# A change to a kernel

A Trainium2 kernel in Tile for eight cores. Each change is traced through the code before it is run; then its result is given, and at the end why.

## The inputs

From the reference program:

~~~python
D_MODEL = 1024
BATCH = 1
SEQ = 4096
DEPTH = 1
CTX_LEN = 256
GRID_W = 64
D_HYENA = D_MODEL // 2
D_RNN = D_MODEL // 2
D_MIX = D_HYENA + D_RNN
RNN_HEADS = 8
RNN_BLOCK = D_RNN // RNN_HEADS
D_IN = 4 * D_HYENA + 2 * D_RNN
HYENA_SHORT = 3
RNN_CONV = 4
FILTER_EMB = 33
FILTER_BANDS = (FILTER_EMB - 1) // 2
FILTER_HIDDEN = 64
FILTER_TARGET = 1e-2
FAST_DECAY = 0.3
SLOW_DECAY = 1.5
RG_C = 8.0
EPS = 1e-6
kernel_name = "hyena_rglru_hybrid_dit_block"
~~~

The reference program's inputs, by name, type and shape, before any split over the cores:

~~~text
x: bfloat16 [1, 4096, 1024]
c: bfloat16 [1, 1024]
ctx: bfloat16 [1, 256, 1024]
c_ctx: bfloat16 [1024]
w_mod: bfloat16 [1, 1024, 3072]
b_mod: bfloat16 [1, 3072]
norm_g: bfloat16 [1, 1024]
w_in: bfloat16 [1, 1024, 3072]
hy_conv_w: bfloat16 [1, 3, 1536]
hy_conv_b: bfloat16 [1, 1536]
f_w1: bfloat16 [1, 33, 64]
f_b1: bfloat16 [1, 64]
f_w2: bfloat16 [1, 64, 64]
f_b2: bfloat16 [1, 64]
f_w3: bfloat16 [1, 64, 64]
f_b3: bfloat16 [1, 64]
f_w4: bfloat16 [1, 64, 1024]
f_freq: bfloat16 [1, 3, 64]
hy_bias: bfloat16 [1, 512]
rg_conv_w: bfloat16 [1, 4, 512]
rg_conv_b: bfloat16 [1, 512]
rg_wa: bfloat16 [1, 2, 8, 64, 64]
rg_ba: bfloat16 [1, 2, 512]
rg_wx: bfloat16 [1, 2, 8, 64, 64]
rg_bx: bfloat16 [1, 2, 512]
rg_lam: bfloat16 [1, 2, 512]
br_norm_h: bfloat16 [1, 512]
br_norm_r: bfloat16 [1, 512]
w_out: bfloat16 [1, 1024, 1024]
final_g: bfloat16 [1024]
~~~

## The kernel

This version passes the check below. Parts that the changes do not touch are left out, as marked.

~~~python
import math
import ml_dtypes
import numpy as np
from concourse import bass, mybir
from concourse.libnrt import (
    TRN2_NUM_CORES_PER_NODE,
    PhysicalAddress,
    get_dma_mask_from_physical,
    logical_to_physical_core_id,
)
from concourse.kernels.custom_comms.operand import DstId, remote_transfer
A = mybir.ActivationFunctionType
OP = mybir.AluOpType
BF = mybir.dt.bfloat16
# ... lines 15 to 17 left out
GROUPS = [list(range(8))]
# ... lines 19 to 31 left out
def fourier_constants():
# ... lines 33 to 49 left out
    gl = np.concatenate(
# ... lines 51 to 70 left out
    return dft1, gl, inv1, m
def filter_constants():
# ... lines 73 to 81 left out
    zt = z.T.reshape(33, 64, 8, 8).transpose(2, 0, 3, 1).reshape(8, 33, 512)
# ... lines 83 to 86 left out
def position_constants():
# ... lines 88 to 92 left out
    for r in range(8):
        for j, tok in enumerate((r * 512 - 2, r * 512 - 1, r * 512 + 512)):
            if 0 <= tok < 4096:
                halo[r, j, :512] = emb[tok // 64]
                halo[r, j, 512:] = emb[tok % 64]
# ... lines 98 to 101 left out
def kernel(tc, ins, outs):
    nc = tc.nc
    out = outs[0]
    V, S, P, T, D = nc.vector, nc.scalar, nc.gpsimd, nc.tensor, nc.sync
    def const(arr, name, dt=NP_BF):
        return nc.inline_tensor(np.ascontiguousarray(arr.astype(dt)), name=name)
    dft1, gl, inv1, mfin = fourier_constants()
# ... lines 109 to 111 left out
    d_gl = const(gl, "k_gl")
# ... lines 113 to 117 left out
    d_col = const(colemb, "k_col")
# ... lines 119 to 121 left out
    d_sel = const(sel, "k_sel")
    d_id = const(np.eye(128), "k_id")
    from contextlib import ExitStack
    with ExitStack() as es:
        sb = es.enter_context(tc.sbuf_pool(name="sb", bufs=1))
        tp = es.enter_context(tc.sbuf_pool(name="tp", bufs=2))
        pp = es.enter_context(tc.psum_pool(name="pp", bufs=2))
        pw = es.enter_context(tc.psum_pool(name="pw", bufs=4))
        def st(shape, dt, name, tag=None):
            return sb.tile(shape, dt, name=name, tag=tag or name)
        def wps(shape=(128, 512), dt=F32, name="wps"):
            return pw.tile(list(shape), dt, name=name, tag="w")
        def pps(shape=(128, 1024), dt=F32, name="pps"):
            return pp.tile(list(shape), dt, name=name, tag="p")
        E = mybir.EngineType
        man = tc.manual_schedule(engines={E.PE, E.Activation, E.DVE, E.Pool, E.SP})
        man.__enter__()
        moda = st([128, 8, 6], F32, "moda")
# ... lines 140 to 147 stand in the diff
        sel8 = tp.tile([8, 4, 128], BF, name="sel8", tag="qt", bufs=4)
        pos_c = st([128, 512], BF, "pos_c")
# ... lines 150 to 162 stand in the diff
        mask = st([128, 8, 3], F32, "mask")
        lrow = ((pid + 7) % 8) * 512 + 510
        rrow = ((pid + 1) % 8) * 512
# ... lines 166 to 172 stand in the diff
        D.dma_start(out=mask[:], in_=d_mask[bass.ds(pid, 1), :, :].rearrange("o p (k j) -> (o p) k j", j=3))
        w_in = ins["w_in"][0].rearrange("(k p) n -> p k n", p=128)
        wg = {}
        def load_group(name, col, tag):
            wg[name] = st([128, 8, 512], BF, "wg_" + name, tag=tag)
            for h in range(4):
                D.dma_start(out=wg[name][:, 2 * h : 2 * h + 2, :], in_=w_in[:, 2 * h : 2 * h + 2, col : col + 512])
        load_group("xr", 2048, "wga")
        cf = st([6, 64], BF, "cf")
        w1b = st([33, 64], BF, "w1b")
        w23b = st([64, 2, 64], BF, "w23b")
        zt_sb = st([33, 512], F32, "zt_sb")
        cnb = st([5, 128], BF, "cnb")
        par = st([20, 512], BF, "par")
        wab = st([128, 2, 128], BF, "wab")
        w4 = st([64, 2, 64], BF, "w4")
        pid_p = P.partition_id()
        P.dma_start(out=w1b[:], in_=ins["f_w1"][0])
        P.dma_start(out=zt_sb[:], in_=d_zt[bass.ds(pid_p, 1), :, :].rearrange("o j t -> (o j) t"))
        P.dma_start(out=cf[3:6, :], in_=ins["f_freq"][0])
        for j, nm in enumerate(("f_b1", "f_b2", "f_b3")):
            P.dma_start(out=cf[j : j + 1, :], in_=ins[nm][0:1, :])
        D.dma_start(out=par[0:9, :], in_=ins["hy_conv_w"][0].rearrange("k (g c) -> (k g) c", c=512))
        D.dma_start(out=par[9:12, :], in_=ins["hy_conv_b"][0].rearrange("(g c) -> g c", c=512))
        D.dma_start(out=par[12:16, :], in_=ins["rg_conv_w"][0])
        D.dma_start(out=par[16:17, :], in_=ins["rg_conv_b"][0:1])
        D.dma_start(out=par[17:18, :], in_=ins["hy_bias"][0:1])
        D.dma_start(out=par[18:19, :], in_=ins["br_norm_h"][0:1])
        D.dma_start(out=par[19:20, :], in_=ins["br_norm_r"][0:1])
        load_group("zr", 2560, "wgd")
        for h in range(2):
            D.dma_start(out=cnb[0:4, h * 64 : (h + 1) * 64], in_=ins["rg_conv_w"][0, :, bass.ds(pid * 64, 64)])
            D.dma_start(out=cnb[4:5, h * 64 : (h + 1) * 64], in_=ins["rg_conv_b"][0:1, bass.ds(pid * 64, 64)])
        ctx_sb = tp.tile([128, 2, 1024], BF, name="ctx_sb", tag="posr", bufs=1)
        wctx = st([128, 8, 2, 64], BF, "wctx", tag="wctx")
        for i in range(2):
            D.dma_start(out=ctx_sb[:, i, :], in_=ins["ctx"][0, i * 128 : (i + 1) * 128, :])
        for h in range(2):
            D.dma_start(out=wctx[:, :, h, :], in_=w_in[:, :, bass.ds(pid * 64 + 2048, 64)])
        V.memset(wab[:], 0.0)
        for j, nm in enumerate(("rg_wa", "rg_wx")):
            for d in range(2):
                D.dma_start(out=wab[d * 64 : (d + 1) * 64, j, d * 64 : (d + 1) * 64], in_=ins[nm][0, d, 0])
        load_group("v", 1024, "wgb")
        load_group("x1", 512, "wgc")
        D.dma_start(
            out=w4[:], in_=ins["f_w4"][0].rearrange("j (d c) -> j d c", d=2)[:, :, bass.ds(pid * 64, 64)]
        )
        win = st([128, 64, 64], BF, "win", tag="kf0")
        for h in range(4):
            D.dma_start(
# ... lines 224 to 226 left out
        inv_sb = st([128, 3, 64], BF, "inv_sb")
        D.dma_start(out=dft_sb[:], in_=d_dft1[:, :, :])
        D.dma_start(out=inv_sb[:], in_=d_inv1[:, :, :])
        load_group("x0", 0, "wga")
        load_group("zh", 1536, "wgd")
        gl_sb = st([128, 64, 128], BF, "gl_sb", tag="gl")
        for h in range(8):
            D.dma_start(out=gl_sb[:, h * 8 : h * 8 + 8, :], in_=d_gl[:, h * 8 : h * 8 + 8, :])
        fgb = st([128, 1024], BF, "fgb", tag="ph")
        D.dma_start(out=fgb[:], in_=ins["final_g"][:].unsqueeze(0).broadcast_to([128, 1024]))
        epst = st([128, 5], F32, "epst")
        V.memset(epst[:, 0:1], EPS)
        V.memset(epst[:, 1:2], math.exp(-1.0))
        V.memset(epst[:, 2:4], -0.5)
        V.memset(epst[:, 4:5], 0.25)
        ones = st([128, 1], BF, "ones")
        V.memset(ones[:], 1.0)
        onesb = st([128, 128], BF, "onesb")
        V.memset(onesb[:], 1.0)
        onesf = st([128, 1], F32, "onesf")
        V.memset(onesf[:], 1.0)
        def rsqrt(dst, mean):
            n, w = dst.shape[0], dst.shape[1]
# ... lines 250 to 259 stand in the diff
        sst = st([128, 8], F32, "sst")
        rst = st([128, 8], F32, "rst")
        def x_sum(i):
            V.tensor_tensor(out=xl[:, i, 0:512], in0=pos_ps[i][:], in1=x_sb[:, i, 0:512], op=OP.add)
            (P if i < 2 else V).tensor_tensor(out=xl[:, i, 512:1024], in0=x_sb[:, i, 512:1024], in1=pos_c[:], op=OP.add)
            S.activation(junk[:], xl[:, i, :], A.Square, scale=1.0 / 32, accum_out=sst[:, i : i + 1])
        def x_norm(i):
            V.tensor_scalar(out=xn[i][:], in0=xl[:, i, :], scalar1=rst[:, i : i + 1], scalar2=None, op0=OP.mult)
        w1f = st([33, 64], F32, "w1f")
        w23f = st([64, 2, 64], F32, "w23f")
        cfs = st([64, 6], F32, "cfs")
        fq = st([64, 3], F32, "fq")
        def mlp_prep():
            cfp = wps([64, 16], BF, "cfp")
            T.transpose(cfp[:, 0:6], cf[:], ident[0:6, 0:6])
            V.tensor_copy(cfs[:], cfp[:, 0:6])
            V.tensor_scalar(out=fq[:], in0=cfs[:, 3:6], scalar1=1.0 / (2 * math.pi), scalar2=None, op0=OP.mult)
        mlp = [zt_sb, None, None]
        mlp_ps = {}
        def mlp_mm(lay):
            lhs = w1f[:] if lay == 0 else w23f[:, lay - 1, :]
            mlp_ps[lay] = wps([64, 512], F32, "fps")
            T.matmul(mlp_ps[lay][:], lhsT=lhs, rhs=mlp[lay][:], start=True, stop=True)
        fus = {}
        def mlp_red(lay):
            fu = fus[lay] = tp.tile([64, 512], F32, name="fu", tag="sqt", bufs=4)
            fn = tp.tile([64, 512], F32, name="fn", tag="sqt", bufs=4)
            V.tensor_scalar(out=fu[:], in0=mlp_ps[lay][:], scalar1=cfs[:, lay : lay + 1], scalar2=fq[:, lay : lay + 1], op0=OP.add, op1=OP.mult)
            V.tensor_scalar(out=fn[:], in0=fu[:], scalar1=MAGIC, scalar2=MAGIC, op0=OP.add, op1=OP.subtract)
            V.tensor_tensor(out=fu[:], in0=fu[:], in1=fn[:], op=OP.subtract)
        def mlp_sin(lay):
            if lay < 2:
                mlp[lay + 1] = tp.tile([64, 512], F32, name="hcur", tag="qt", bufs=4)
                S.activation(mlp[lay + 1][:], fus[lay][:], A.Sin, scale=6.283185)
            else:
                mlp.append(st([64, 512], BF, "hl", tag="par"))
                S.activation(mlp[3][:], fus[lay][:], A.Sin, scale=6.283185)
        xt = [pps([128, 4, 512], BF, f"xt{g}") for g in range(2)]
        def x_transpose(i):
            for k in range(8):
                T.transpose(
                    xt[k // 4][:, k % 4, i * 128 : (i + 1) * 128], xn[i][:, k * 128 : (k + 1) * 128], ident[:]
                )
        pos_ps = []
        for i in range(4):
            pos_ps.append(wps(name="pos_ps"))
            T.matmul(pos_ps[i][:], lhsT=sel8[:, i, :], rhs=row8[:], start=True, stop=True)
        def h_sum():
            V.tensor_tensor(out=xh[:], in0=xh[:], in1=ph[:], op=OP.add)
            S.activation(junk[0:3], xh[:], A.Square, scale=1.0 / 32, accum_out=sst[0:3, 4:5])
        mps = wps([128, 3, 2], F32, "mps")
# ... lines 311 to 335 stand in the diff
        x_norm(2)
        x_norm(3)
        x_transpose(2)
        x_transpose(3)
        rsqrt(rst[0:3, 4:5], sst[0:3, 4:5])
        V.tensor_scalar(out=xh[:], in0=xh[:], scalar1=rst[0:3, 4:5], scalar2=None, op0=OP.mult)
        xth = wps([128, 8, 4], BF, "xth")
        for k in range(8):
            T.transpose(xth[:, k, 0:3], xh[:, k * 128 : (k + 1) * 128], ident[0:3, 0:3])
        mlp_mm(0)
        cc.wait_inc(cc.sems[0], n, acquire=[moda[:]])
        mod_cc.__exit__(None, None, None)
        mod = moda[:].rearrange("p r (j v) -> p (r j) v", v=2)
        modf = moda[:].rearrange("p r f -> p (r f)")
        gsc = st([128, 2, 8], F32, "gsc")
        for v in range(2):
            V.scalar_tensor_tensor(
                out=gsc[:, v, :], in0=mod[:, 8:16, v], scalar=1.0, in1=cn[:, 0:8], op0=OP.add, op1=OP.mult
# ... lines 354 to 357 left out
        def xm_half(g):
            cols = slice(g * 256, g * 256 + 256)
            dcol = slice(g * 256 + 2, g * 256 + 258)
            for k in range(8):
                src = xt[k // 4][:, k % 4, cols]
                if k < 4:
                    V.tensor_scalar(
                        out=xm[:, k, dcol], in0=src, scalar1=gsc[:, 0, k : k + 1], scalar2=shift(k, 0), op0=OP.mult, op1=OP.add
                    )
                else:
                    S.activation(xm[:, k, dcol], src, A.Identity, bias=shift(k, 0), scale=gsc[:, 0, k : k + 1])
        xm_half(0)
        xhm = st([128, 8, 3], F32, "xhm")
        V.tensor_tensor(out=xhm[:], in0=xth[:, :, 0:3], in1=gsc[:, 0, :].unsqueeze(2).broadcast_to([128, 8, 3]), op=OP.mult)
        V.tensor_tensor(out=xhm[:], in0=xhm[:], in1=mod[:, 0:8, 0].unsqueeze(2).broadcast_to([128, 8, 3]), op=OP.add)
        V.tensor_tensor(out=xm[:, :, 0:2], in0=xhm[:, :, 0:2], in1=mask[:, :, 0:2], op=OP.mult)
        V.tensor_tensor(out=xm[:, :, 514:515], in0=xhm[:, :, 2:3], in1=mask[:, :, 2:3], op=OP.mult)
        xm_half(1)
        mlp_prep()
        parp = wps([128, 4, 20], BF, "parp")
        for t in range(4):
            T.transpose(parp[:, t, :], par[:, t::4], ident[0:20, 0:20])
        prm = st([128, 4, 20], F32, "prm")
        V.tensor_copy(prm[:], parp[:])
        P.dma_start(out=w23b[:, 0, :], in_=ins["f_w2"][0])
        P.dma_start(out=w23b[:, 1, :], in_=ins["f_w3"][0])
        for j, nm in enumerate(("rg_ba", "rg_bx", "rg_lam")):
            P.dma_start(out=cnr[j : j + 1, :], in_=ins[nm][0].rearrange("d c -> (d c)").unsqueeze(0))
        def pr(t, j):
            return prm[:, t, j : j + 1]
        chain = st([128, 2, 64, 64], BF, "chain")
        hall = chain[0:64, 0]
        xc2 = st([128, 4096], BF, "xc2")
        xu = st([64, 64, 64], BF, "xu", tag="xy")
        at = st([128, 4096], F32, "at")
        it = xc2
        hh = None
        def proj(name, t, halo=True):
            ps = pps(name="prj")
            for k in range(8):
                lhs = wg[name][:, k, t::4]
                if halo:
                    T.matmul(ps[:, 0:512], lhsT=lhs, rhs=xm[:, k, 0:512], start=k == 0, stop=k == 7)
                    T.matmul(ps[:, 512:515], lhsT=lhs, rhs=xm[:, k, 512:515], start=k == 0, stop=k == 7)
                else:
                    T.matmul(ps[:, 0:512], lhsT=lhs, rhs=xm[:, k, 2:514], start=k == 0, stop=k == 7)
            return ps
        def conv(ps, t, taps, bias, center, dst):
            acc = tp.tile([128, 512], F32, name="cacc", tag="sqt", bufs=4)
# ... lines 407 to 442 left out
        def ctx_proj():
# ... lines 444 to 454 left out
            for j in range(1, 4):
                for lo_, hi_ in ((0, 128),) if j < 3 else ((0, 64), (64, 128)):
                    dst = cxa[:] if j < 3 else (xcc[lo_:hi_, :] if lo_ == 0 else xcc[lo_:hi_, ::-1])
# ... lines 458 to 468 left out
        def gates(xc, width, a_t, ix_o):
            tix = tp.tile([128, 512], BF, name="tix", tag="vt", bufs=3)[:, 0:width]
            for j, dst in ((0, a_t), (1, tix)):
                ps = wps([128, 512], F32, "gps")
# ... lines 473 to 486 left out
        def rnn_scan(m):
            V.tensor_tensor_scan(
                out=hh[:, ch_sl(m)], data0=at[:, ch_sl(m)], data1=it[:, ch_sl(m)],
                initial=h0[:, 0:1] if m == 0 else hh[:, m * 512 - 1 : m * 512], op0=OP.mult, op1=OP.add,
            )
        def evac(dst, src, eng):
            if eng == "a":
                S.copy(dst, src)
            else:
                V.tensor_copy(dst, src)
        def fb_batch(b):
            ps = wps([128, 8, 64], F32, "fbp")
            for j in range(8):
                n2 = b * 8 + j
                for h in range(2):
                    T.matmul(ps[h * 64 : (h + 1) * 64, j, :], lhsT=hall[:, n2, :], rhs=w4[:, h, :], start=True, stop=True)
            V.tensor_tensor(
                out=fb[:, :, b * 8 : b * 8 + 8], in0=ps[:].rearrange("p j c -> p c j"), in1=win[:, :, b * 8 : b * 8 + 8], op=OP.mult
            )
# ... lines 506 to 512 left out
        def l1_done():
            l1ps = wps([64, 1], F32, "l1ps")
            T.matmul(l1ps[:], lhsT=l1p[:], rhs=onesf[:], start=True, stop=True)
            V.reciprocal(linv[:], l1ps[:])
            V.tensor_scalar(out=linv[:], in0=linv[:], scalar1=2.0 / 8192, scalar2=None, op0=OP.mult)
        def s1_batch(dst, src, kp, mats, b, eng):
            ps = wps([128, 8, 64], F32, "s1p")
            for j in range(8):
                for h in range(2):
                    T.matmul(
                        ps[h * 64 : (h + 1) * 64, j, :], lhsT=src[0:kp, b * 8 + j, :], rhs=dft_sb[0:kp, mats[h], :],
                        start=True, stop=True,
                    )
            evac(dst[:, :, b * 8 : b * 8 + 8], ps[:].rearrange("p j k -> p k j"), eng)
        def k_batch(r, b, eng):
            ps = wps([128, 8, 64], F32, "kp")
            for j in range(8):
                k1 = b * 8 + j
                for h in range(2):
                    T.matmul(
                        ps[h * 64 : (h + 1) * 64, j, :], lhsT=gl_sb[:, k1, r * 64 : (r + 1) * 64], rhs=chain[:, r, k1, :],
                        start=True, stop=True,
                    )
            evac(kri[r][:, :, b * 8 : b * 8 + 8], ps[:].rearrange("p k c -> p c k"), eng)
# ... lines 537 to 539 left out
        zs = {}
        def zr_tile(t):
            ps = proj("zr", t, halo=False)
# ... lines 543 to 547 left out
        def zh_tile(t):
            ps = proj("zh", t, halo=False)
            if t == 0:
                zs["zh"] = st([128, 4, 512], BF, "zhs", tag="xcs")
            S.copy(zs["zh"][:, t, :], ps[:, 0:512])
        def zh_silu(t):
            z = zs["zh"][:, t, :]
            S.activation(z, z, A.Silu)
        def zh_gate(t):
            z = zs["zh"][:, t, :]
            V.tensor_scalar(out=z, in0=z, scalar1=pr(t, 18), scalar2=None, op0=OP.mult)
            P.tensor_tensor(out=z, in0=z, in1=x0s[:, t, :], op=OP.mult)
        with tc.collective(replica_groups=GROUPS, shared_outs=[chain[:], xc2[:], xu[:]], sems=9) as cc:
            def xr_tile(t):
                ps = proj("xr", t)
                conv(ps, t, [(0, 12), (1, 13), (3, 15)], 16, (2, 14), xcs[:, t, :])
                return cc.remote_dma_broadcast_einops(
                    xc2[t:64:4, :], xcs[:, t, :], remote_sem=cc.sems[1 + t],
                    rearrange="R (S q) n -> S q (R n)", sizes=dict(q=16),
# ... lines 567 to 585 left out
            nh = cc.remote_dma_broadcast_einops(
                hall.rearrange("p (r a) b -> p r (a b)", r=8), mlp[3][:], remote_sem=cc.sems[0], repeat="R p f -> S p R f"
# ... lines 588 to 591 left out
            gbc = st([128, 1024], BF, "gbc", tag="zt_sb")
            for s_ in range(4):
                cc.wait_inc(cc.sems[1 + s_], n, acquire=[xc2[:]])
            for m in range(4):
                P.tensor_copy(
                    xc2[64:128, m * 1024 : (m + 1) * 1024], xc2[0:64, (3 - m) * 1024 : (4 - m) * 1024][:, ::-1]
                )
            cc.wait_inc(cc.sems[0], nh, acquire=[chain[:]])
            fb = st([128, 64, 64], BF, "fb", tag="kf1")
            for i in range(12):
# ... lines 602 to 604 left out
                elif i % 2 == 0:
                    vt = tp.tile([128, 512], BF, name="vt", tag="vv", bufs=2)
                    hconv(proj("v", t), t, 2, vt[:])
                else:
                    xt1 = tp.tile([128, 512], BF, name="xt1", tag="xt1", bufs=1)
                    hconv(proj("x1", t), t, 1, xt1[:])
                    P.tensor_tensor(out=us[:, t, :], in0=vt[:], in1=xt1[:], op=OP.mult)
                    nu = cc.remote_dma_broadcast_einops(
                        xu[:, t::4, :], us[:, t, :].rearrange("p (j n) -> p j n", j=8), remote_sem=cc.sems[5 + t],
                        rearrange="R (S q) j n -> S (R j) q n", sizes=dict(q=16),
                    )
                if i == 0:
                    ctx_transpose(1)
                    S.activation(lt[:, 2:3], lt[:, 1:2], A.Ln, bias=1.0)
                    V.tensor_tensor(out=nsp[:], in0=lt[:, 2:3], in1=lt[:, 3:4], op=OP.add)
                    V.tensor_scalar(out=nsp[:], in0=nsp[:], scalar1=-4.0, scalar2=None, op0=OP.mult)
                if i == 1:
# ... lines 622 to 628 stand in the diff
                if i == 11:
                    for h in range(2):
                        gps = wps(name="gps2")
                        for k in range(4):
                            T.matmul(gps[:, k * 128 : (k + 1) * 128], lhsT=onesb[:], rhs=gdiag[:, 4 * h + k, :], start=True, stop=True)
                        S.copy(gbc[:, h * 512 : (h + 1) * 512], gps[:])
                if 3 <= i < 11:
                    m = i - 3
# ... lines 637 to 645 stand in the diff
                        s1_batch(chain[:, 1], fb, 128, (2, 3), b, "a" if b % 2 else "v")
                    l1_part(t)
            for t in range(4):
                cc.wait_inc(cc.sems[5 + t], nu, acquire=[xu[:]])
        wo = [None, None]
        def load_wo(b, tag):
            wo[b] = st([128, 4, 1024], BF, f"wo{b}", tag=tag)
            for t in range(4):
                D.dma_start(out=wo[b][:, t, :], in_=ins["w_out"][0, b * 512 + t : b * 512 + 512 : 4])
        def scale_wo(b, t):
            P.tensor_tensor(out=wo[b][:, t, :], in0=wo[b][:, t, :], in1=gbc[:], op=OP.mult)
        load_wo(1, "wga")
        hh = st([128, 4096], BF, "hh")
        rnn_b(cs[:], ci[:])
# ... lines 660 to 706 stand in the diff
            yrs = {}
            def yr_tile(t, eng):
                yr = tp.tile([128, 512], BF, name="yr", tag=("vv", "vv", "xt1", "cxa")[t], bufs=(2, 2, 1, 1)[t])
                eng.tensor_tensor(out=yr[:], in0=hf[:, 0, t, :], in1=hf[:, 1, t, ::-1], op=OP.add)
                eng.tensor_tensor(out=zr[:, t, :], in0=zr[:, t, :], in1=yr[:], op=OP.mult)
                yrs[t] = yr
            def yr_square(t):
                S.activation(hf[:, 1, t, :], yrs[t][:], A.Square, scale=512**-0.5)
            def z_batch(b):
                ps = wps([128, 8, 64], F32, "zp")
                for j in range(8):
# ... lines 718 to 733 stand in the diff
                if i not in pbs:
                    pbs[i] = pps(name="pb")
                out_half(i, 1, pbs[i], halves)
            def rec_add(i):
                for n_ in range(2):
                    V.scalar_tensor_tensor(
# ... lines 740 to 780 stand in the diff
                    T.matmul(ssr[:, i : i + 1], lhsT=hf[:, 1, t, i * 128 : (i + 1) * 128], rhs=ones[:], start=t == 0, stop=t == 3)
# ... lines 782 to 788 stand in the diff
                    n2 = b * 8 + j
                    T.matmul(ps[:, j, :], lhsT=zc[:, n2, :], rhs=m_sb[:, n2, :], start=True, stop=True)
                dst = yc[:, :, b * 8 : b * 8 + 8]
                src = ps[:].rearrange("p j n -> p n j")
                if b % 2 == 0:
                    S.activation(dst, src, A.Copy, scale=linv[:, 0:1])
                else:
                    V.tensor_scalar(out=dst, in0=src, scalar1=linv[:, 0:1], scalar2=None, op0=OP.mult)
            tot = 0
            for t in range(4):
                tot += cc.remote_dma_broadcast_einops(
# ... lines 800 to 826 stand in the diff
            fs2 = {}
            ssh = {}
            def stage_a(i):
                tok = slice(i * 128, (i + 1) * 128)
                V.tensor_tensor(out=yh[:, :, tok], in0=yh[:, :, tok], in1=us[:, :, tok], op=OP.add)
# ... lines 832 to 843 stand in the diff
                fs2[i] = tp.tile([128, 3], F32, name="fs2", tag="fs2", bufs=2)
                V.reciprocal(rs[:, i, 0:1], rs[:, i, 0:1])
# ... lines 846 to 852 stand in the diff
                V.tensor_scalar(out=fs2[i][:, 2:3], in0=fs2[i][:, 0:1], scalar1=EPS, scalar2=None, op0=OP.add)
                S.activation(frs[:, i : i + 1], fs2[i][:, 1:2], A.Sqrt, bias=fs2[i][:, 2:3])
            def stage_d(i):
                V.reciprocal(frs[:, i : i + 1], frs[:, i : i + 1])
                S.activation(fin[i][:, 512:1024], o1[i][1][:], A.Copy, scale=frs[:, i : i + 1])
                V.scalar_tensor_tensor(
                    out=fin[i][:, 0:512], in0=o1[i][0][:], scalar=frs[:, i : i + 1], in1=fgb[:, 0:512], op0=OP.mult, op1=OP.mult
                )
                V.tensor_tensor(out=fin[i][:, 512:1024], in0=fin[i][:, 512:1024], in1=fgb[:, 512:1024], op=OP.mult)
            stage_a(0)
            stage_r(0)
            stage_a(1)
            for i in range(4):
                stage_b(i)
                stage_c(i)
                if i < 2:
                    stage_a(i + 2)
# ... lines 870 to 875 stand in the diff
                def phys(q):
                    return logical_to_physical_core_id(first + q, arm.node_id_4, trn_type="TRN2")
                if r:
# ... lines 879 to 896 stand in the diff
            def own(i):
                D.dma_start(out=out[0, i * 128 : (i + 1) * 128, :], in_=fin[i][:])
            own(0)
# ... lines 900 to 906 stand in the diff
~~~

## The check

Each version is built for the chip and then run in the instruction-level simulator with its race detector on. The run must end, and the outputs must be finite and agree with the reference within bounds. A version can fail by a data race, a semaphore race, a deadlock, NaN or inf, wrong values, a read of memory that it has not written, or a refusal by the build. The simulator fills memory that was never written with NaN and refuses most reads of bytes that still belong to an earlier tile. Tile gives a tile its slot at its first write; tiles of one tag take their slots in the order in which the code first writes them, while other ready work may be reordered; a deadlock over slots is found when the kernel is built.

## Change 1, to the kernel above

~~~diff
--- before.py
+++ after.py
@@ -140,8 +140,7 @@
         mod_cc = tc.collective(replica_groups=GROUPS, shared_outs=[moda[:]], sems=1)
         cc = mod_cc.__enter__()
         ident = st([128, 128], BF, "ident")
-        cc2 = st([16, 128], BF, "cc2")
-        cna = st([11, 128], BF, "cna")
+        cc2 = st([27, 128], BF, "cc2")
         cnr = st([3, 128], BF, "cnr")
         x_sb = st([128, 4, 1024], BF, "x_sb")
         row8 = tp.tile([8, 512], BF, name="row8", tag="qt", bufs=4)
@@ -150,13 +149,13 @@
         wm = st([128, 8, 384], BF, "wm", tag="gl")
         w_mod = ins["w_mod"][0].rearrange("(k p) n -> p k n", p=128)
         D.dma_start(out=wm[:, 0:4, :], in_=w_mod[:, 0:4, :])
-        S.dma_start(out=sel8[:], in_=d_sel[:, :, :])
         S.dma_start(out=cc2[0:8, :], in_=ins["c"][0].rearrange("(k p) -> k p", p=128))
         S.dma_start(out=cc2[8:16, :], in_=ins["c_ctx"].rearrange("(k p) -> k p", p=128))
-        S.dma_start(out=cna[0:8, :], in_=ins["norm_g"][0].rearrange("(k p) -> k p", p=128))
-        S.dma_start(out=cna[8:11, :], in_=ins["b_mod"][0].rearrange("(k p) -> k p", p=128))
+        S.dma_start(out=cc2[16:24, :], in_=ins["norm_g"][0].rearrange("(k p) -> k p", p=128))
+        S.dma_start(out=cc2[24:27, :], in_=ins["b_mod"][0].rearrange("(k p) -> k p", p=128))
         S.dma_start(out=ident[:], in_=d_id[:, :])
-        S.dma_start(out=pos_c[:], in_=d_col[:, :])
+        S.dma_start(out=wm[:, 4:8, :], in_=w_mod[:, 4:8, :])
+        S.dma_start(out=sel8[:], in_=d_sel[:, :, :])
         pid = D.partition_id()
         xh = st([3, 1024], BF, "xh")
         ph = st([3, 1024], BF, "ph")
@@ -166,7 +165,8 @@
         D.dma_start(out=row8[:], in_=d_row[bass.ds(pid * 8, 8), :])
         for i in range(4):
             D.dma_start(out=x_sb[:, i, :], in_=ins["x"][0, bass.ds(pid * 512 + i * 128, 128), :])
-        D.dma_start(out=wm[:, 4:8, :], in_=w_mod[:, 4:8, :])
+            if i == 0:
+                D.dma_start(out=pos_c[:], in_=d_col[:, :])
         D.dma_start(out=xh[0:2, :], in_=ins["x"][0, bass.ds(lrow, 2), :])
         D.dma_start(out=xh[2:3, :], in_=ins["x"][0, bass.ds(rrow, 1), :])
         D.dma_start(out=ph[:], in_=d_hpos[bass.ds(pid, 1), :, :].rearrange("o j n -> (o j) n"))
@@ -250,10 +250,10 @@
             tmp = tp.tile([128, 2], F32, name="rs_tmp", tag="rs_tmp")
             V.tensor_scalar(out=tmp[0:n, 0:w], in0=mean, scalar1=EPS, scalar2=None, op0=OP.add)
             P.tensor_tensor(out=dst, in0=tmp[0:n, 0:w], in1=epst[0:n, 2 : 2 + w], op=OP.pow)
-        cnp = wps([128, 16], BF, "cnp")
-        T.transpose(cnp[:], cc2[:], ident[0:16, 0:16])
+        cnp = wps([128, 28], BF, "cnp")
+        T.transpose(cnp[:, 0:27], cc2[:], ident[0:27, 0:27])
         sc = st([128, 8, 2], BF, "sc")
-        S.activation(sc[:].rearrange("p k v -> p v k"), cnp[:].rearrange("p (v k) -> p v k", v=2), A.Silu)
+        S.activation(sc[:].rearrange("p k v -> p v k"), cnp[:, 0:16].rearrange("p (v k) -> p v k", v=2), A.Silu)
         xl = x_sb
         xn = [tp.tile([128, 1024], BF, name="xn", tag="xn", bufs=4) for _ in range(4)]
         junk = st([128, 1024], BF, "junk0", tag="junk")
@@ -311,25 +311,23 @@
         for j in range(3):
             for k in range(8):
                 T.matmul(mps[:, j, :], lhsT=wm[:, k, j * 128 : (j + 1) * 128], rhs=sc[:, k, :], start=k == 0, stop=k == 7)
-        cnq = wps([128, 16], BF, "cnq")
-        T.transpose(cnq[:, 0:11], cna[:], ident[0:11, 0:11])
         x_sum(0)
-        x_sum(1)
-        x_sum(2)
-        V.tensor_copy(w1f[:], w1b[:])
-        x_sum(3)
         cn = st([128, 11], F32, "cn")
-        V.tensor_copy(cn[:], cnq[:, 0:11])
+        V.tensor_copy(cn[:], cnp[:, 16:27])
         modl = st([128, 3, 2], F32, "modl")
         for v in range(2):
             V.tensor_tensor(out=modl[:, :, v], in0=mps[:, :, v], in1=cn[:, 8:11], op=OP.add)
         n = cc.remote_dma_broadcast_einops(
             moda[:], modl[:].rearrange("p j v -> p (j v)"), remote_sem=cc.sems[0], repeat="R p f -> S p R f"
         )
+        x_sum(1)
+        x_sum(2)
+        V.tensor_copy(w1f[:], w1b[:])
+        x_sum(3)
+        h_sum()
         rsqrt(rst[:, 0:2], sst[:, 0:2])
         x_norm(0)
         x_norm(1)
-        h_sum()
         x_transpose(0)
         x_transpose(1)
         rsqrt(rst[:, 2:4], sst[:, 2:4])
@@ -622,7 +620,7 @@
                     ctx_proj()
                     for k in range(8):
                         P.tensor_scalar(out=gdiag[:, k, :], in0=ident[:], scalar1=shift(16 + k, 0), scalar2=None, op0=OP.mult)
-                if i == 2:
+                if i == 3:
                     gates(xcc[:], 256, ca[:], ci[:])
                     cs = tp.tile([128, 256], F32, name="cs", tag="cxa", bufs=1)
                     rnn_a(ca[:], cs[:])
@@ -637,9 +635,9 @@
                     gates(xc2[:, ch_sl(m)], 512, at[:, ch_sl(m)], xc2[:, ch_sl(m)])
                     q_m[m] = tp.tile([128, 512], F32, name="q_t", tag="xn" if m < 4 else "qt", bufs=4)
                     rnn_a(at[:, ch_sl(m)], q_m[m][:])
-                if 2 <= i < 8:
-                    fb_batch(i - 2)
-                if i in (6, 7):
+                if 3 <= i < 8:
+                    fb_batch(i - 3)
+                if 5 <= i < 8:
                     fb_batch(i)
                 if i >= 8:
                     for b in (2 * t, 2 * t + 1):
@@ -660,47 +658,72 @@
         ch = tp.tile([128, 256], F32, name="ch", tag="cxa", bufs=1)
         hf = st([128, 2, 4, 512], BF, "hf", tag="wgb")
         yh = tp.tile([128, 4, 512], BF, name="yh", tag="posr", bufs=1)
+        back = tc.collective(replica_groups=GROUPS, shared_outs=[hf[:], yh[:]], sems=2)
+        cc = back.__enter__()
         au = st([128, 64, 64], BF, "au", tag="wgc")
-        kri = [st([128, 64, 64], BF, f"k{r}", tag=f"kf{r}") for r in range(2)]
         for b in range(8):
             rnn_b(q_m[b][:], it[:, ch_sl(b)])
-            s1_batch(chain[:, 0], fb, 128, (0, 1), b, "v" if b < 2 else "a")
-            if b == 2:
+            s1_batch(au[:], xu[:], 64, (0, 1), b, "a")
+            s1_batch(chain[:, 0], fb, 128, (0, 1), b, "v" if b < 3 else "a")
+            if b == 1:
                 V.tensor_tensor_scan(out=ch[:], data0=ca[:], data1=ci[:], initial=0.0, op0=OP.mult, op1=OP.add)
                 V.tensor_copy(h0[:], ch[:, 255:256])
-            if b >= 2 and b % 2 == 1:
+            if b >= 2:
+                rnn_scan(b - 2)
+            if b >= 3 and b % 2 == 1:
                 zh_tile(b // 2 - 1)
-            if b >= 3:
-                rnn_scan(b - 3)
         zh_tile(3)
-        for b in range(8):
-            k_batch(1, b, "a")
-            if b < 3:
-                rnn_scan(b + 5)
-            k_batch(0, b, "a" if b < 4 else "v")
-            if b % 2:
-                scale_wo(1, b // 2)
-        back = tc.collective(replica_groups=GROUPS, shared_outs=[hf[:], yh[:]], sems=2)
-        cc = back.__enter__()
+        ubs = st([128, 8, 64, 8], BF, "ubs", tag="xy")
+        pr12 = [st([128, 64, 64], BF, f"pr{r}", tag=f"kf{r}") for r in range(2)]
+        def u_batch(b):
+            ps = wps([128, 8, 64], F32, "up")
+            for j in range(8):
+                k1 = b * 8 + j
+                T.matmul(ps[:, j, :], lhsT=gl_sb[:, k1, :], rhs=au[:, k1, :], start=True, stop=True)
+            S.copy(ubs[:, b], ps[:].rearrange("p k c -> p c k"))
+        def p_batch(r, b):
+            ps = wps([128, 8, 64], F32, "kp")
+            for j in range(8):
+                k1 = b * 8 + j
+                for h in range(2):
+                    T.matmul(
+                        ps[h * 64 : (h + 1) * 64, j, :], lhsT=gl_sb[:, k1, r * 64 : (r + 1) * 64], rhs=chain[:, r, k1, :],
+                        start=True, stop=True,
+                    )
+            V.tensor_tensor(
+                out=pr12[r][:, :, b * 8 : b * 8 + 8], in0=ps[:].rearrange("p k c -> p c k"), in1=ubs[:, b], op=OP.mult
+            )
+        u_batch(0)
+        u_batch(1)
+        rnn_scan(6)
+        rnn_scan(7)
         tot = 0
         for t in range(4):
-            for d in range(2):
-                tot += cc.remote_dma_broadcast_einops(
-                    hf[:, d, t, :],
-                    hh[t:64:4, :] if d == 0 else hh[64 + t : 128 : 4, :].rearrange("q (s n) -> q s n", n=512)[:, ::-1, :],
-                    remote_sem=cc.sems[0],
-                    rearrange="R q (S n) -> S (R q) n" if d == 0 else "R q S n -> S (R q) n", sizes=dict(n=512),
-                )
+            scale_wo(1, t)
+            if t == 1:
+                for t_ in range(4):
+                    for d in range(2):
+                        tot += cc.remote_dma_broadcast_einops(
+                            hf[:, d, t_, :],
+                            hh[t_:64:4, :] if d == 0 else hh[64 + t_ : 128 : 4, :].rearrange("q (s n) -> q s n", n=512)[:, ::-1, :],
+                            remote_sem=cc.sems[0],
+                            rearrange="R q (S n) -> S (R q) n" if d == 0 else "R q S n -> S (R q) n", sizes=dict(n=512),
+                        )
         for b in range(8):
-            s1_batch(au[:], xu[:], 64, (0, 1), b, "v" if b % 2 else "a")
-        m_sb = st([128, 64, 64], BF, "m_sb", tag="xy")
+            if b < 6:
+                u_batch(b + 2)
+            p_batch(1, b)
+            p_batch(0, b)
+            if b == 3:
+                l1_done()
+        load_wo(0, "wgc")
+        m_sb = st([128, 64, 64], BF, "m_sb", tag="gl")
         for h in range(4):
             D.dma_start(out=m_sb[:, h * 16 : h * 16 + 16, :], in_=d_m[:, h * 16 : h * 16 + 16, :])
         yc = st([64, 64, 64], BF, "yc", tag="at")
         o1 = [[tp.tile([128, 512], F32, name="o1", tag=tg, bufs=4) for tg in ("qt", "sqt")] for _ in range(4)]
         rs = st([128, 4, 2], F32, "rs")
         if True:
-            pr12 = chain
             zr = zs["zr"]
             zc = st([128, 64, 64], BF, "zc", tag="xm")
             cc.wait_inc(cc.sems[0], tot, acquire=[hf[:]])
@@ -718,16 +741,16 @@
                     c = b * 8 + j
                     for h in range(2):
                         o = ps[h * 64 : (h + 1) * 64, j, :]
-                        T.matmul(o, lhsT=pr12[:, 0, c, :], rhs=inv_sb[:, h, :], start=True, stop=False)
-                        T.matmul(o, lhsT=pr12[:, 1, c, :], rhs=inv_sb[:, 2 if h == 0 else 0, :], start=False, stop=True)
-                evac(zc[:, :, b * 8 : b * 8 + 8], ps[:].rearrange("p j n -> p n j"), "v" if b < 4 else "a")
+                        T.matmul(o, lhsT=pr12[0][:, c, :], rhs=inv_sb[:, h, :], start=True, stop=False)
+                        T.matmul(o, lhsT=pr12[1][:, c, :], rhs=inv_sb[:, 2 if h == 0 else 0, :], start=False, stop=True)
+                evac(zc[:, :, b * 8 : b * 8 + 8], ps[:].rearrange("p j n -> p n j"), "v" if b in (3, 5, 7) else "a")
             pbs = {}
             def out_half(i, b, ps, halves=(0, 1)):
                 tok = slice(i * 128, (i + 1) * 128)
                 for n_ in halves:
                     for t in range(4):
                         T.matmul(
-                            ps[:, n_ * 512 : (n_ + 1) * 512], lhsT=zs["zr" if b else "zh"][:, t, tok],
+                            ps[:, n_ * 512 : (n_ + 1) * 512] if ps.shape[1] > 512 else ps[:], lhsT=zs["zr" if b else "zh"][:, t, tok],
                             rhs=wo[b][:, t, n_ * 512 : (n_ + 1) * 512], start=t == 0, stop=t == 3,
                         )
             def rec_half(i, halves=(0, 1)):
@@ -740,41 +763,22 @@
                         out=o1[i][n_][:], in0=pbs[i][:, n_ * 512 : (n_ + 1) * 512], scalar=rs[:, i, 1:2],
                         in1=xl[:, i, n_ * 512 : (n_ + 1) * 512], op0=OP.mult, op1=OP.add,
                     )
-            yr_tile(0, V)
-            yr_tile(1, V)
-            yr_tile(2, P)
-            yr_tile(3, P)
-            for b in range(8):
-                ps = wps([128, 8, 64], F32, "up")
-                for j in range(8):
-                    k1 = b * 8 + j
-                    T.matmul(ps[:, j, :], lhsT=gl_sb[:, k1, :], rhs=au[:, k1, :], start=True, stop=True)
-                ub = tp.tile([128, 64, 8], BF, name="ub", tag="vt", bufs=3)
-                S.copy(ub[:], ps[:].rearrange("p k c -> p c k"))
-                for r in range(2):
-                    (P if r and b in (5, 7) else V).tensor_tensor(
-                        out=pr12[:, r, :, b * 8 : b * 8 + 8], in0=ub[:], in1=kri[r][:, :, b * 8 : b * 8 + 8], op=OP.mult
-                    )
-                if b == 3:
-                    l1_done()
-            load_wo(0, "wgc")
-            for t in range(4):
-                yr_square(t)
             for t in range(4):
                 zh_silu(t)
-            for b in range(4):
+            for t in range(4):
+                yr_tile(t, P if t == 3 else V)
+            for b in range(8):
                 z_batch(b)
+                if b in (2, 4, 6):
+                    yr_square(b // 2 - 1)
+            yr_square(3)
             rec_half(0)
             for t in range(4):
                 zh_gate(t)
                 V.tensor_scalar(out=us[:, t, :], in0=us[:, t, :], scalar1=pr(t, 17), scalar2=None, op0=OP.mult)
-            for b in range(4, 8):
-                z_batch(b)
             for t in range(4):
                 if t < 2:
                     scale_wo(0, t)
-                else:
-                    V.tensor_tensor(out=wo[0][:, t, :], in0=wo[0][:, t, :], in1=gbc[:], op=OP.mult)
             ssr = wps([128, 4], F32, "ssr")
             for i in range(4):
                 for t in range(4):
@@ -782,7 +786,6 @@
             S.activation(rs[:, :, 1], ssr[:], A.Sqrt, bias=epst[:, 0:1])
             V.reciprocal(rs[:, :, 1], rs[:, :, 1])
             rec_add(0)
-            rec_half(1, (0,))
             for b in range(8):
                 ps = wps([64, 8, 64], F32, "yp")
                 for j in range(8):
@@ -800,27 +803,28 @@
                     yh[:, t, :], yc[t::4].rearrange("q a b -> q (a b)"), remote_sem=cc.sems[1],
                     rearrange="R q (S n) -> S (R q) n", sizes=dict(n=512),
                 )
-            rec_half(1, (1,))
+            rec_half(1)
             rec_half(2)
-            rec_half(3)
+            for t in (2, 3):
+                V.tensor_tensor(out=wo[0][:, t, :], in0=wo[0][:, t, :], in1=gbc[:], op=OP.mult)
             rec_add(1)
-            for i in (2, 3):
+            def rec_late(i):
                 for n_ in range(2):
                     S.activation(o1[i][n_][:], pbs[i][:, n_ * 512 : (n_ + 1) * 512], A.Copy, scale=rs[:, i, 1:2])
                     P.tensor_tensor(out=o1[i][n_][:], in0=o1[i][n_][:], in1=xl[:, i, n_ * 512 : (n_ + 1) * 512], op=OP.add)
+            rec_late(2)
             cc.wait_inc(cc.sems[1], tot, acquire=[yh[:]])
             back.__exit__(None, None, None)
-        obuf = [
-            [(st([128, 7, 1024], BF, "ob0", tag="gl"), 0, 7)],
-            [(st([128, 4, 1024], BF, "ob1a", tag="kf0"), 0, 4), (st([128, 3, 1024], BF, "ob1b", tag="kf1"), 4, 7)],
-            [(st([128, 7, 1024], BF, "ob2", tag="chain"), 0, 7)],
-            [(st([128, 4, 1024], BF, "ob3a", tag="wga"), 0, 4), (st([128, 3, 1024], BF, "ob3b", tag="xy"), 4, 7)],
-        ]
-        obs = [b_ for g_ in obuf for b_, _, _ in g_]
+        ob0 = st([128, 7, 1024], BF, "ob0", tag="gl")
+        ob1 = st([128, 7, 1024], BF, "ob1", tag="chain")
+        ob2 = [st([128, 3 + g, 1024], BF, f"ob2{g}", tag=("kf1", "kf0")[g]) for g in range(2)]
+        ob3 = [st([128, 3 + g, 1024], BF, f"ob3{g}", tag=("wgd", "xc2")[g]) for g in range(2)]
+        obuf = [[ob0[:, 0:3, :], ob0[:, 3:7, :]], [ob1[:, 0:3, :], ob1[:, 3:7, :]], [o[:] for o in ob2], [o[:] for o in ob3]]
+        obs = [b_ for g_ in obuf for b_ in g_]
         fin = [tp.tile([128, 1024], BF, name=f"fin{i}", tag="xn", bufs=4) for i in range(4)]
         fss = st([128, 4], F32, "fss")
         frs = st([128, 4], F32, "frs")
-        with tc.collective(replica_groups=GROUPS, shared_outs=[b_[:] for b_ in obs], sems=4) as cc:
+        with tc.collective(replica_groups=GROUPS, shared_outs=obs, sems=8) as cc:
             zh = zs["zh"]
             junk2 = st([128, 1024], BF, "junk2", tag="junk")
             pa = {}
@@ -832,12 +836,12 @@
                 V.tensor_tensor(out=zh[:, :, tok], in0=zh[:, :, tok], in1=yh[:, :, tok], op=OP.mult)
                 V.tensor_tensor(out=yh[:, :, tok], in0=yh[:, :, tok], in1=x0s[:, :, tok], op=OP.mult)
                 S.activation(us[:, :, tok], yh[:, :, tok], A.Square, scale=512**-0.5)
-                pa[i] = pps(name="pa")
-                out_half(i, 0, pa[i], (0,))
-                ssh[i] = wps([128, 1], F32, "ssh")
+                pa[i] = [wps(name="pa") for _ in range(2)]
+                out_half(i, 0, pa[i][0], (0,))
+                ssh[i] = pps([128, 1], F32, "ssh")
                 for t in range(4):
                     T.matmul(ssh[i][:], lhsT=us[:, t, tok], rhs=ones[:], start=t == 0, stop=t == 3)
-                out_half(i, 0, pa[i], (1,))
+                out_half(i, 0, pa[i][1], (1,))
             def stage_r(i):
                 S.activation(rs[:, i, 0:1], ssh[i][:], A.Sqrt, bias=epst[:, 0:1])
             def stage_b(i):
@@ -846,7 +850,7 @@
                 for n_ in range(2):
                     col = slice(n_ * 512, (n_ + 1) * 512)
                     V.scalar_tensor_tensor(
-                        out=o1[i][n_][:], in0=pa[i][:, col], scalar=rs[:, i, 0:1], in1=o1[i][n_][:], op0=OP.mult, op1=OP.add
+                        out=o1[i][n_][:], in0=pa[i][n_][:], scalar=rs[:, i, 0:1], in1=o1[i][n_][:], op0=OP.mult, op1=OP.add
                     )
                     S.activation(junk2[:, col], o1[i][n_][:], A.Square, scale=1.0 / 32, accum_out=fs2[i][:, n_ : n_ + 1])
             def stage_c(i):
@@ -870,6 +874,10 @@
                 stage_d(i)
                 if i < 3:
                     stage_r(i + 1)
+                if i == 0:
+                    rec_half(3)
+                if i == 1:
+                    rec_late(3)
             for arm in tc.SwitchCoreId([mybir.EngineType.Pool], n=4 * NODE):
                 r = arm.logical % 8
                 first = arm.logical - r
@@ -879,18 +887,19 @@
                     pa_ = PhysicalAddress.from_phys(phys(0))
                     mask_ = get_dma_mask_from_physical(arm.pa.phys, phys(0))
                     for i in range(4):
-                        dst = next(b_[:, r - 1 - lo_, :] for b_, lo_, hi_ in obuf[i] if lo_ <= r - 1 < hi_)
+                        dst = obuf[i][r // 4][:, r - max(1, 4 * (r // 4)), :]
                         cc.remote_dma_fused([
                             remote_transfer(
-                                dst_ids=[DstId(rid=pa_.rid, pnc=pa_.pnc)], dma_engine_mask=mask_, remote_sem=cc.sems[i].sem,
+                                dst_ids=[DstId(rid=pa_.rid, pnc=pa_.pnc)], dma_engine_mask=mask_, remote_sem=cc.sems[2 * i + r // 4].sem,
                                 src=fin[i][:], dst=dst,
                             )
                         ])
                 else:
-                    cc.wait_entry_barrier(synchronizes=[b_[:] for b_ in obs])
-                    tot = sum(get_dma_mask_from_physical(phys(q), arm.pa.phys).bit_count() for q in range(1, 8))
-                    for i in range(4):
-                        cc.wait_inc(cc.sems[i], tot, acquire=[b_[:] for b_, _, _ in obuf[i]])
+                    cc.wait_entry_barrier(synchronizes=obs)
+                    for g in range(2):
+                        tot = sum(get_dma_mask_from_physical(phys(q), arm.pa.phys).bit_count() for q in range(max(1, 4 * g), 4 * g + 4))
+                        for i in range(4):
+                            cc.wait_inc(cc.sems[2 * i + g], tot, acquire=[obuf[i][g]])
         man.__exit__(None, None, None)
         pid_all = nc.partition_id()
         with tc.If(pid_all == 0):
@@ -900,7 +909,7 @@
             own(1)
             for i in range(4):
                 rows = out[0, 512:4096, :].rearrange("(r x) d -> x r d", x=512)[i * 128 : (i + 1) * 128]
-                for b_, lo_, hi_ in obuf[i]:
-                    D.dma_start(out=rows[:, lo_:hi_, :], in_=b_[:])
+                D.dma_start(out=rows[:, 0:3, :], in_=obuf[i][0])
+                D.dma_start(out=rows[:, 3:7, :], in_=obuf[i][1])
                 if i < 2:
                     own(i + 2)
~~~

### Trace

1. Hunks, in order.
 - `cna` merges into `cc2` [27,128].
 - S and D queue DMAs are reordered; `wm[:,4:8]` goes to S and `pos_c` to D.
 - `cnp` becomes [128,28]. `cnq` is gone, and `cn` is read from `cnp[:,16:27]`. The modl send moves before `x_sum(1)`, and `h_sum` moves earlier.
 - Context gates move from i=2 to i=3; `fb_batch` is remapped.
 - `back` is entered earlier. `au` is built in the b loop and scans move one trip forward. New tiles: `ubs` (tag xy) and `pr12` (kf0/kf1). `kri` is gone; `m_sb` moves to gl.
 - The z, yr and rec order changes. `pa` moves to PSUM tag w as two tiles, `ssh` to tag p, and `rec_half(3)`/`rec_late(3)` move into the final loop.
 - The `ob*` buffers are retagged, with 8 semaphores for two sender groups.

2. Transpose operands. `T.transpose(cnp[:, 0:27], cc2[:], ident[0:27, 0:27])` takes 27 partitions and gives [128,27]. Rows 0-7, 8-15, 16-23 and 24-26 of `cc2` are all filled by the four S DMAs. The count is odd and the elements are bf16; the PSUM page of the Trainium skill says such a transpose zeroes the half-word after the last element. That is column 27, inside the 28-wide tile and never read. Silu reads 0:16 and `cn` gets 16:27, norm_g then b_mod, the same 8+3 layout as before.

3. Do the four w slots deadlock at the start? PE order is cnp, pos_ps 0-3, mps. cnp and pos 0-2 fill four slots; pos 3 and mps need two releases. DVE runs `x_sum(0)`, freeing pos 0, then `V.tensor_copy(cn[:], cnp[:, 16:27])`, freeing cnp (Silu comes first on ACT). Only then does DVE wait on mps at `modl`. Both releases stand ahead of that wait, so there is no cycle. With `x_sum(1)` placed after modl, the margin is exactly zero slots, but enough.

4. Inputs at the start. `wm` halves come on two queues into disjoint bytes, and the mps matmuls read both through tracked tiles. `sel8`, `row8` and `pos_c` all have a DMA before their reader. `h_sum` reads `xh` and `ph`, loaded on SP before `fgb`, which takes tag ph; SP waits there for `h_sum`, which needs nothing loaded after `fgb`. `w1f` is still copied before `mlp_mm(0)`. `rsqrt(rst[:,0:2])` follows `x_sum(1)`.

5. `fb_batch`: i=3..7 give 0,1,2,3,4, and `5 <= i < 8` adds 5,6,7. All eight precede i=8, where `s1_batch(chain[:, 1], fb, ...)` begins. The gates at i=3 use `xcc` from `ctx_proj` at i=1; `cs` is still made before `rnn_b(cs[:], ci[:])`. Part of that block is left out.

6. b loop. `h0` is written at b=1 and `rnn_scan(0)` runs at b=2, after it. Trips 2..7 scan 0..5, then 6 and 7 follow: eight in all, each after its own `rnn_b`. `zh_tile` at b=3,5,7 gives 0,1,2, then 3. `au` (wgc) replaces the x1 weights, whose last projection was at i≤11. `xu` was acquired by the four waits on `sems[5+t]`.

7. Could `ubs` or `pr12` overwrite live data? `ubs` is 8·64·8·2 = 8192 B, equal to `xu`, and is first written in `u_batch(0)`, after `s1_batch(au, xu)` for b=7. `pr12[0]` takes kf0 (`win`, last read at i=7); `pr12[1]` takes kf1 (`fb`, last read by `chain[:,0]` at b=7 and by `l1_part`). The first `p_batch` is later than all.

8. Product loop. u_batch 0 and 1 run before, and trip b issues b+2: trip 0 gives 2 and trip 5 gives 7. `p_batch` reads `ubs[:, b]`, always written. Shapes: `ps` rearranged is [128,64,8], as are `ubs[:,b]` and the output slice. DVE has one PSUM input and one SBUF input, which is legal; `ubs` is bf16 in SBUF, `ps` fp32. K no longer rounds to bf16, so accuracy does not fall. `linv` is set at b=3, before yc. `k_batch` still names `kri` but no printed line calls it.

9. `back`: `hf` (wgb, former v weights) and `yh` (posr, former `ctx_sb`) have no later reader in the old tiles. The sends read `hh` after `rnn_scan(7)`. `tot` is consumed by the `sems[0]` wait before being reset for yh.

10. SP queue: `load_wo(0,"wgc")` waits for `au`, ending at `u_batch(7)`; `m_sb` (gl) waits for `gl_sb`, ending at `p_batch(0,7)`. Neither producer depends on these loads. wo[0] is scaled for t=0,1 on Pool and t=2,3 on DVE, all before `stage_a(0)`.

11. yr: `yr_square(0,1,2)` at b=2,4,6 and 3 after, each behind its `yr_tile`. `hf[:,1,t]` is overwritten only after being read, and `ssr` matmuls come later. z_batch reads both `pr12` tiles complete.

12. p tag in the tail (2 slots). pbs0 X, pbs1 Y, pbs2 X after `rec_add(0)`. ssh0 takes Y after `rec_add(1)`, ssh1 X after `rec_late(2)`, ssh2 Y after `stage_r(0)`, pbs3 X after `stage_r(1)`. ssh3 in `stage_a(3)` needs Y, freed by `stage_r(2)`, written later in the code. Is that a cycle? ACT goes Square(3), `stage_d(1)`, `stage_r(2)`. Square(3) needs only DVE; `stage_d(1)` needs frs[1], from DVE work that reads pa[1]; `stage_r(2)` needs ssh2, already done on PE. None waits on the blocked ssh3 matmul, so PE resumes.

13. w tag in the tail: pa[0] and pa[1] fill four; pa[2] follows `stage_b(0)`, pa[3] follows `stage_b(1)`. Each half is 512 fp32, one bank. `out_half` picks `ps[:]` for width 512. `ssh` has its own bank pair. `rec_late(3)` writes `o1[3]` at i=1, before `stage_b(3)`.

14. `ob*` lifetimes and sizes. wga stays with wo[1], which `rec_half(3)` still reads. ob0 (14336 B) sits in gl after `m_sb`; ob1 in chain after `p_batch`; ob20/ob21 in kf1/kf0 after `z_batch`; ob30 (6144 B) in wgd after `zh_tile(3)`; ob31 (8192 B) in xc2 after the last scan. The tag of `zs["zr"]`, read by `rec_half(3)`, is left out; the wgd, xc2, kf, chain and gl slots all have other known holders while zr is live.

15. Semaphores: r=1..3 use `sems[2*i]`, index r-1 = 0..2; r=4..7 use `sems[2*i+1]`, index r-4 = 0..3. The waits sum q in 1..3 and 4..7. Every increment is counted once. The stores write rows 0:3 and 3:7 accordingly. Partial-tile APs as `shared_outs` (`ob0[:, 0:3, :]`) are new; how the builder treats them is not printed, but the two slices are disjoint and each is acquired.

16. Weighing. No certain fault appears. The riskiest new access is the ssh3 slot of step 12, closed by `stage_r(i + 1)` on ACT not depending on stage 3's matmuls; next are the partial `shared_outs` slices. The forecast is that it passes.

Verdict before the run: it passes the check (chance of passing: 80 in 100).

### Result

The version passed the check.

## Why change 1 passed

A near version deadlocked:

~~~text
concourse.bass_interp.DeadlockException: Deadlock detected!
Tile cnq_294 (needed by I-295, InstMatmult from kernel.py::316) is waiting for a slot of tag 'w' of pool 'pw' (bufs=4); all of that tag's slots are held by mps_269, pos_ps_263, pos_ps_265, pos_ps_267.
Tile wg_x0_212 (needed by I-213, InstDMACopy from kernel.py::180) is waiting for a slot of tag 'wga' of pool 'sb' (bufs=1); all of that tag's slots are held by wg_xr_144.
If the tiles on a line above must be live at the same time, raise bufs= for their tag or give some of them another tag.
[cut]
~~~

From that version to this one:

~~~diff
--- before.py
+++ after.py
@@ -141,6 +141,5 @@
         cc = mod_cc.__enter__()
         ident = st([128, 128], BF, "ident")
-        cc2 = st([16, 128], BF, "cc2")
-        cna = st([11, 128], BF, "cna")
+        cc2 = st([27, 128], BF, "cc2")
         cnr = st([3, 128], BF, "cnr")
         x_sb = st([128, 4, 1024], BF, "x_sb")
@@ -153,9 +152,9 @@
         S.dma_start(out=cc2[0:8, :], in_=ins["c"][0].rearrange("(k p) -> k p", p=128))
         S.dma_start(out=cc2[8:16, :], in_=ins["c_ctx"].rearrange("(k p) -> k p", p=128))
+        S.dma_start(out=cc2[16:24, :], in_=ins["norm_g"][0].rearrange("(k p) -> k p", p=128))
+        S.dma_start(out=cc2[24:27, :], in_=ins["b_mod"][0].rearrange("(k p) -> k p", p=128))
         S.dma_start(out=ident[:], in_=d_id[:, :])
         S.dma_start(out=wm[:, 4:8, :], in_=w_mod[:, 4:8, :])
         S.dma_start(out=sel8[:], in_=d_sel[:, :, :])
-        S.dma_start(out=cna[0:8, :], in_=ins["norm_g"][0].rearrange("(k p) -> k p", p=128))
-        S.dma_start(out=cna[8:11, :], in_=ins["b_mod"][0].rearrange("(k p) -> k p", p=128))
         pid = D.partition_id()
         xh = st([3, 1024], BF, "xh")
@@ -252,8 +251,8 @@
             V.tensor_scalar(out=tmp[0:n, 0:w], in0=mean, scalar1=EPS, scalar2=None, op0=OP.add)
             P.tensor_tensor(out=dst, in0=tmp[0:n, 0:w], in1=epst[0:n, 2 : 2 + w], op=OP.pow)
-        cnp = wps([128, 16], BF, "cnp")
-        T.transpose(cnp[:], cc2[:], ident[0:16, 0:16])
+        cnp = wps([128, 28], BF, "cnp")
+        T.transpose(cnp[:, 0:27], cc2[:], ident[0:27, 0:27])
         sc = st([128, 8, 2], BF, "sc")
-        S.activation(sc[:].rearrange("p k v -> p v k"), cnp[:].rearrange("p (v k) -> p v k", v=2), A.Silu)
+        S.activation(sc[:].rearrange("p k v -> p v k"), cnp[:, 0:16].rearrange("p (v k) -> p v k", v=2), A.Silu)
         xl = x_sb
         xn = [tp.tile([128, 1024], BF, name="xn", tag="xn", bufs=4) for _ in range(4)]
@@ -313,9 +312,7 @@
             for k in range(8):
                 T.matmul(mps[:, j, :], lhsT=wm[:, k, j * 128 : (j + 1) * 128], rhs=sc[:, k, :], start=k == 0, stop=k == 7)
-        cnq = wps([128, 16], BF, "cnq")
-        T.transpose(cnq[:, 0:11], cna[:], ident[0:11, 0:11])
         x_sum(0)
         cn = st([128, 11], F32, "cn")
-        V.tensor_copy(cn[:], cnq[:, 0:11])
+        V.tensor_copy(cn[:], cnp[:, 16:27])
         modl = st([128, 3, 2], F32, "modl")
         for v in range(2):
@@ -876,9 +873,10 @@
                     stage_a(i + 2)
                 stage_d(i)
+                if i < 3:
+                    stage_r(i + 1)
                 if i == 0:
                     rec_half(3)
+                if i == 1:
                     rec_late(3)
-                if i < 3:
-                    stage_r(i + 1)
             for arm in tc.SwitchCoreId([mybir.EngineType.Pool], n=4 * NODE):
                 r = arm.logical % 8
~~~

The tightest place is the four-slot PSUM tag `w` at the start. Six tiles are written in PE order: `cnp`, four `pos_ps`, `mps`. `cnp` and the first three `pos_ps` fill the slots; the last `pos_ps` and `mps` need two releases. DVE gives them before it waits for `mps`: `x_sum(0)` frees `pos_ps[0]`, and `V.tensor_copy(cn[:], cnp[:, 16:27])` is the last read of `cnp`.

The near version needs a seventh tile, `cnq`. Its message lists `mps` and three `pos_ps` as holders. The third release would be `x_sum(1)`, which stands after the `cn` copy on DVE, and that copy waits for `cnq`: a cycle. Before change 1 all four `x_sum` calls preceded the copy, so slots came free. Carrying the 27 rows in `cc2` removes the seventh tile. The `wg_x0` line is likely a consequence, since `wg_xr` is then never read.

The deciding rule is bounded slots filled in written order, as in the stated build rules and the message, on engines that `tc.manual_schedule` keeps to their own written order, as this kernel does for DVE.

The `stage_r` hunk keeps a second place open. With `rec_late(3)` ahead of `stage_r(1)` on ACT, `pbs[3]` would need the slot of `ssh[1]`, which only `stage_r(1)` frees; likely a further deadlock in the near version, not run.

On a chip. No chip run of this version is shown, and a pass in the simulator leaves that open.

The trace in hindsight. Step 3 decided it: two releases for two waiting tiles, both ahead of the `mps` wait. Step 12 correctly places `pbs[3]` "after `stage_r(1)`", the second order this version needs, although it tests only the `ssh3` wait as a possible cycle. Step 16 ranks `ssh3` as riskiest; the near run shows the start of tag `w` as the place that broke.

Step 7 rests on the body of `l1_part`, step 5 on part of the projection loop, and step 14 on the tag of `zr`, all left out. The pass settles step 15's open doubt for the build and simulator: slices of one tile in `shared_outs` are accepted.

To carry over. When work on one engine is moved ahead of calls that release PSUM slots, count the tag's tiles in written order against the releases that precede each wait. Do the same where a late read on an engine stands before that engine's own releasing read.
